# A change to a kernel

A Trainium2 kernel in Tile. Each change is traced through the code before it is run; then its result is given, and at the end why.

## The reference

~~~python
import math
import jax, jax.numpy as jnp
from jax import lax
import numpy as np
D_MODEL = 1024
BATCH = 1
SEQ = 512
DEPTH = 2
N_A = DEPTH // 2
N_B = DEPTH - N_A
POOL_WINDOWS = (2, 4, 8, 16)
N_POOL_GROUPS = len(POOL_WINDOWS)
GROUP_CH = D_MODEL // N_POOL_GROUPS
HEAD_DIM = 64
N_Q_HEADS = D_MODEL // HEAD_DIM
N_KV_HEADS = 4
Q_PER_KV = N_Q_HEADS // N_KV_HEADS
WINDOW = 128
BLOCK = 128
ROPE_THETA = 10000.0
ATTN_SCALE = 1.0 / math.sqrt(HEAD_DIM)
NEG_INF = -1e30
D_FF = 2816
CONV_WIDTH = 3
RMS_EPS = 1e-6
kernel_name = "yoco_pool_swa_sink_hybrid"
def rms_norm(x, g):
    xf = x.astype(jnp.float32)
    y = xf * lax.rsqrt(jnp.mean(xf * xf, axis=-1, keepdims=True) + RMS_EPS)
    return (y * g.astype(jnp.float32)).astype(x.dtype)
def pool_mixer(h, w_pool, scale):
    B, S, D = h.shape
    hf = h.astype(jnp.float32)
    csum = jnp.concatenate([jnp.zeros((B, 1, D), jnp.float32), jnp.cumsum(hf, axis=1)], axis=1)
    t = jnp.arange(1, S + 1)
    diffs = []
    for gi, w in enumerate(POOL_WINDOWS):
        sl = slice(gi * GROUP_CH, (gi + 1) * GROUP_CH)
        lo = jnp.maximum(t - w, 0)
        cnt = jnp.minimum(t, w).astype(jnp.float32)
        mean = (csum[:, 1:, sl] - csum[:, lo, sl]) / cnt[None, :, None]
        diffs.append(mean - hf[..., sl])
    d = jnp.stack(diffs, axis=2).astype(h.dtype)
    y = jnp.einsum('bsgc,gcd->bsgd', d, w_pool).reshape(B, S, D)
    return y * scale
def conv_glu_ffn(h, w_in, conv_w, conv_b, w_out):
    S = h.shape[1]
    u = h @ w_in
    up = jnp.pad(u, ((0, 0), (CONV_WIDTH - 1, 0), (0, 0)))
    u = sum(conv_w[k] * up[:, k:k + S] for k in range(CONV_WIDTH)) + conv_b
    gate, val = jnp.split(u, 2, axis=-1)
    return (jax.nn.gelu(gate, approximate=True) * val) @ w_out
def rope(x, cos, sin):
    xf = x.astype(jnp.float32)
    x1, x2 = jnp.split(xf, 2, axis=-1)
    return jnp.concatenate([x1 * cos - x2 * sin, x2 * cos + x1 * sin], axis=-1).astype(x.dtype)
def rope_tables(positions):
    inv_freq = 1.0 / (ROPE_THETA ** (jnp.arange(0, HEAD_DIM, 2, dtype=jnp.float32) / HEAD_DIM))
    ang = positions.astype(jnp.float32)[..., None] * inv_freq
    return jnp.cos(ang)[:, :, None, :], jnp.sin(ang)[:, :, None, :]
def band_blocks(t):
    B, S = t.shape[:2]
    nb = S // BLOCK
    tb = t.reshape(B, nb, BLOCK, N_KV_HEADS, HEAD_DIM)
    prev = jnp.pad(tb, ((0, 0), (1, 0), (0, 0), (0, 0), (0, 0)))[:, :-1]
    return jnp.concatenate([prev, tb], axis=2).astype(jnp.float32)
def swa_sink_attention(q, kk, vv, sinks):
    B, S = q.shape[:2]
    nb = S // BLOCK
    qb = q.reshape(B, nb, BLOCK, N_KV_HEADS, Q_PER_KV, HEAD_DIM).astype(jnp.float32) * ATTN_SCALE
    s = jnp.einsum('bnqhgd,bnkhd->bnhgqk', qb, kk)
    qi = jnp.arange(BLOCK)[:, None]
    kj = jnp.arange(2 * BLOCK)[None, :]
    rel = BLOCK + qi - kj
    blk = jnp.arange(nb)[:, None, None]
    valid = (rel >= 0) & (rel < WINDOW) & (blk * BLOCK + kj - BLOCK >= 0)
    s = jnp.where(valid[None, :, None, None], s, NEG_INF)
    sink = sinks.astype(jnp.float32).reshape(N_KV_HEADS, Q_PER_KV)[None, None, :, :, None, None]
    m = jnp.maximum(jnp.max(s, axis=-1, keepdims=True), sink)
    p = jnp.exp(s - m)
    denom = jnp.sum(p, axis=-1) + jnp.exp(sink - m)[..., 0]
    o = jnp.einsum('bnhgqk,bnkhd->bnhgqd', p, vv) / denom[..., None]
    o = o.transpose(0, 1, 4, 2, 3, 5).reshape(B, S, N_Q_HEADS * HEAD_DIM)
    return o.astype(q.dtype)
def setup_inputs(seed: int = 0) -> dict:
    key = jax.random.key(seed)
    ks = jax.random.split(key, 20)
    f32 = jnp.float32
    D, F = D_MODEL, D_FF
    HQD, HKVD = N_Q_HEADS * HEAD_DIM, N_KV_HEADS * HEAD_DIM
    def gain(k, shape):
        return 1.0 + 0.05 * jax.random.normal(k, shape, f32)
    x = jax.random.normal(ks[0], (BATCH, SEQ, D), f32)
    positions = jnp.broadcast_to(jnp.arange(SEQ, dtype=jnp.int32)[None, :], (BATCH, SEQ))
    return {
        "x": x,
        "positions": positions,
        "mix_pre_g": gain(ks[1], (DEPTH, D)),
        "mix_post_g": gain(ks[2], (DEPTH, D)),
        "pool_w": jax.random.normal(ks[3], (N_A, N_POOL_GROUPS, GROUP_CH, GROUP_CH), f32) * GROUP_CH ** -0.5,
        "pool_scale": 1.0 + 0.1 * jax.random.normal(ks[4], (N_A, D), f32),
        "kv_norm_g": gain(ks[5], (D,)),
        "w_kv": jax.random.normal(ks[6], (D, 2 * HKVD), f32) * D ** -0.5,
        "w_q": jax.random.normal(ks[7], (N_B, D, HQD), f32) * D ** -0.5,
        "w_o": jax.random.normal(ks[8], (N_B, HQD, D), f32) * HQD ** -0.5,
        "sinks": jax.random.normal(ks[9], (N_B, N_Q_HEADS), f32),
        "ffn_pre_g": gain(ks[10], (DEPTH, D)),
        "ffn_post_g": gain(ks[11], (DEPTH, D)),
        "ffn_w_in": jax.random.normal(ks[12], (DEPTH, D, 2 * F), f32) * D ** -0.5,
        "ffn_conv_w": jax.random.normal(ks[13], (DEPTH, CONV_WIDTH, 2 * F), f32) * CONV_WIDTH ** -0.5,
        "ffn_conv_b": 0.01 * jax.random.normal(ks[14], (DEPTH, 2 * F), f32),
        "ffn_w_out": jax.random.normal(ks[15], (DEPTH, F, D), f32) * F ** -0.5,
    }
def reference(x, positions, mix_pre_g, mix_post_g, pool_w, pool_scale, kv_norm_g, w_kv,
              w_q, w_o, sinks, ffn_pre_g, ffn_post_g, ffn_w_in, ffn_conv_w, ffn_conv_b, ffn_w_out):
    B, S, D = x.shape
    cos, sin = rope_tables(positions)
    kk = vv = None
    for layer in range(DEPTH):
        h = rms_norm(x, mix_pre_g[layer])
        if layer < N_A:
            m = pool_mixer(h, pool_w[layer], pool_scale[layer])
        else:
            if layer == N_A:
                hkv = rms_norm(x, kv_norm_g)
                kv = (hkv @ w_kv).reshape(B, S, 2, N_KV_HEADS, HEAD_DIM)
                k_shared = rope(kv[:, :, 0], cos, sin)
                kk, vv = band_blocks(k_shared), band_blocks(kv[:, :, 1])
            j = layer - N_A
            q = rope((h @ w_q[j]).reshape(B, S, N_Q_HEADS, HEAD_DIM), cos, sin)
            m = swa_sink_attention(q, kk, vv, sinks[j]) @ w_o[j]
        x = x + rms_norm(m, mix_post_g[layer])
        f = conv_glu_ffn(rms_norm(x, ffn_pre_g[layer]), ffn_w_in[layer], ffn_conv_w[layer],
                         ffn_conv_b[layer], ffn_w_out[layer])
        x = x + rms_norm(f, ffn_post_g[layer])
    return x
_drawn_inputs = setup_inputs
def setup_inputs(seed=0):
    import zlib
    import numpy as np
    out = dict(_drawn_inputs(seed))
    spreads = {}
    factors = {'sinks': 2.681, 'ffn_conv_b': 3.54}
    for name, (base, spread) in spreads.items():
        noise = np.random.default_rng([zlib.crc32(name.encode()), seed]).standard_normal(out[name].shape)
        drawn = base * np.exp(spread * noise) if base else spread * noise
        out[name] = __import__('jax').numpy.asarray(drawn.astype(out[name].dtype))
    for name, factor in factors.items():
        out[name] = (out[name] * factor).astype(out[name].dtype)
    return out
~~~

## The kernel

This version passes the check below.

~~~python
import math
from contextlib import ExitStack
import numpy as np
import concourse.bass as bass
import concourse.tile as tile
from concourse import mybir
F32 = mybir.dt.float32
F32R = mybir.dt.float32r
I32 = mybir.dt.int32
AF = mybir.ActivationFunctionType
ALU = mybir.AluOpType
PSUM = bass.MemoryType.PSUM
P = 128
S = 512
D = 1024
NB = S // P
KC = D // P
FF = 2816
NF = FF // P
NH = 16
NKV = 4
HD = 64
WINDOWS = (2, 4, 8, 16)
EPS = 1e-6
SCALE = 1.0 / math.sqrt(HD)
NEG = -1e30
THETA = 10000.0
U_POOL = 0
U_IN = (1, 44)
U_OUT = (23, 66)
U_K, U_V, U_Q, U_O = 34, 35, 36, 40
N_UNITS = 77
N_SLOTS = 4
C_ID = 0
C_GAIN = 128
C_LATE = C_GAIN + 24
C_MASK = C_LATE
C_FREQ = C_MASK + 256
C_CONV = C_FREQ + 32
C_END = C_CONV + 2 * 44 * 4
EDGE = max(WINDOWS)
TWO_PI = 2.0 * math.pi
MAGIC = 12582912.0
def _pieces(v, bits, n):
    out = []
    for _ in range(n - 1):
        q = 2.0 ** (math.floor(math.log2(v)) + 1 - bits)
        c = math.floor(v / q) * q
        out.append(c)
        v -= c
    out.append(float(np.float32(v)))
    return out
def build(nc, tc, ctx, a, out):
    ctx_mix = ExitStack()
    pw = ctx.enter_context(tc.tile_pool(name="pw", bufs=N_SLOTS))
    pc = ctx.enter_context(tc.tile_pool(name="pc", bufs=1))
    ps = ctx.enter_context(tc.tile_pool(name="ps", bufs=8, space=PSUM))
    def bank(name):
        return ps.tile([P, 512], F32, tag="ps", name=name)
    warm = pc.tile([P, P], F32, tag="t4", name="warm", bufs=3)
    nc.vector.memset(warm, 1.0)
    row = pc.tile([P, D], F32, tag="bc", name="row", bufs=2)
    nc.vector.memset(row, 0.0)
    nc.sync.dma_start(row[0:1], a["pool_scale"])
    x = [pc.tile([P, D], F32, tag="x", name=f"x{b}", bufs=4) for b in range(NB)]
    for h in range(2):
        nc.sync.dma_start(x[0][:, h * 512 : (h + 1) * 512], a["x"][0][:, h * 512 : (h + 1) * 512])
    cst = pc.tile([P, C_END], F32, tag="cst", name="cst")
    nc.sync.dma_start(cst[:, :C_LATE], a["cst"][:, :C_LATE])
    ident = cst[:, C_ID : C_ID + P]
    mask = cst[:, C_MASK : C_MASK + 256]
    freq = cst[:, C_FREQ : C_FREQ + 32]
    def gain_col(which, kc):
        o = C_GAIN + which * KC + kc
        return cst[:, o : o + 1]
    def conv_col(l, ch, k):
        o = C_CONV + (l * 44 + ch) * 4 + k
        return cst[:, o : o + 1]
    mhalf = pc.tile([P, 1], F32, tag="mhalf", name="mhalf")
    nc.gpsimd.memset(mhalf, -0.5)
    raws, slots = {}, {}
    def load(i):
        if i in raws or i >= N_UNITS:
            return
        r = pw.tile([P, 2048], F32, tag="raw", name=f"raw{i}", bufs=2)
        nc.sync.dma_start(r, a["ws"][i])
        raws[i] = r
    def scale(i, q):
        load(i)
        o = C_GAIN + (1 if i >= U_Q else 2) * KC + 2 * q
        r3 = raws[i][:, q * 512 : (q + 1) * 512].rearrange("p (k c) -> p k c", k=2)
        nc.gpsimd.tensor_tensor(r3, r3, cst[:, o : o + 2].unsqueeze(2).to_broadcast([P, 2, 256]), ALU.mult)
    deferred = []
    def piece(i, q, low=None, defer=False):
        if q == 0:
            load(i)
            slots[i] = (pw.tile([P, 2048], F32R, tag="wh", name=f"wh{i}"), pw.tile([P, 2048], F32R, tag="wl", name=f"wl{i}"))
        s = slice(q * 512, (q + 1) * 512)
        r, hi, lo = raws[i][:, s], slots[i][0][:, s], slots[i][1][:, s]
        nc.scalar.copy(hi, r)
        def rest():
            (low or nc.vector).tensor_tensor(lo, r, hi.bitcast(F32), ALU.subtract)
            if q == 3:
                for k in (1, 2):
                    load(i + k)
        if defer:
            deferred.append(rest)
        else:
            rest()
    def split(i):
        if i in slots or i >= N_UNITS:
            return
        load(i)
        r = raws[i]
        if U_K <= i < U_O:
            for q in range(4):
                scale(i, q)
            for q in range(4):
                piece(i, q)
            return
        hi = pw.tile([P, 2048], F32R, tag="wh", name=f"wh{i}")
        lo = pw.tile([P, 2048], F32R, tag="wl", name=f"wl{i}")
        for h in range(2):
            s = slice(h * 1024, (h + 1) * 1024)
            nc.scalar.copy(hi[:, s], r[:, s])
            nc.vector.tensor_tensor(lo[:, s], r[:, s], hi[:, s].bitcast(F32), ALU.subtract)
        slots[i] = (hi, lo)
        for k in (1, 2):
            load(i + k)
    def ahead(i):
        for k in range(i, i + N_SLOTS):
            split(k)
    def bcast_row(ap, name):
        t = pc.tile([P, D], F32, tag="bc", name=name, bufs=2)
        nc.sync.dma_start(t, ap.partition_broadcast(P))
        return t
    def rstd_of(src, junk, name):
        ss = pc.tile([P, 4], F32, tag="ss", name=f"ss_{name}", bufs=6)
        for h in range(2):
            nc.scalar.activation(junk[:, h * 512 : (h + 1) * 512], src[h], AF.Square, scale=1.0 / math.sqrt(D),
                                 accum_out=ss[:, h : h + 1])
        nc.gpsimd.tensor_scalar(ss[:, 0:1], ss[:, 0:1], EPS, None, ALU.add)
        nc.gpsimd.tensor_tensor(ss[:, 2:3], ss[:, 0:1], ss[:, 1:2], ALU.add)
        nc.gpsimd.tensor_tensor(ss[:, 3:4], ss[:, 2:3], mhalf, ALU.pow)
        return ss[:, 3:4]
    def halves(t):
        return [t[:, h * 512 : (h + 1) * 512] for h in range(2)]
    def post_norm(b, acc, grow, name, store=None):
        t = pc.tile([P, D], F32, tag="t4", name=f"pt_{name}{b}", bufs=3)
        r = rstd_of(acc, t, f"p_{name}{b}")
        gs, ts_, xs = halves(grow), halves(t), halves(x[b])
        for h in range(2):
            nc.vector.tensor_tensor(ts_[h], acc[h], gs[h], ALU.mult)
        for h in range(2):
            nc.vector.scalar_tensor_tensor(xs[h], ts_[h], r, xs[h], ALU.mult, ALU.add)
            if store is not None:
                nc.sync.dma_start(store[b][:, h * 512 : (h + 1) * 512], xs[h])
    def pre_norm(b, grow, name):
        xn = pc.tile([P, D], F32, tag="t4", name=f"xn_{name}{b}", bufs=3)
        r = rstd_of(halves(x[b]), xn, f"n_{name}{b}")
        for h in range(2):
            o, i = halves(xn)[h], halves(x[b])[h]
            if grow is None:
                nc.vector.tensor_scalar(o, i, r, None, ALU.mult)
            else:
                nc.vector.scalar_tensor_tensor(o, i, r, halves(grow)[h], ALU.mult, ALU.mult)
        return xn
    def new_xT(name):
        h = pc.tile([P, NB, KC, P], F32R, tag="xTh", name=f"xTh_{name}")
        l = pc.tile([P, NB, KC, P], F32R, tag="xTl", name=f"xTl_{name}")
        return h, l
    def transpose_in(b, xn, xT, name):
        for h in range(2):
            pt = bank(f"tr_{name}{b}{h}")
            for k in range(4):
                kc = h * 4 + k
                nc.tensor.transpose(pt[:, k * P : (k + 1) * P], xn[:, kc * P : (kc + 1) * P], ident)
            hi = xT[0][:, b, h * 4 : (h + 1) * 4, :].rearrange("p k t -> p (k t)")
            lo = xT[1][:, b, h * 4 : (h + 1) * 4, :].rearrange("p k t -> p (k t)")
            nc.scalar.copy(hi, pt)
            nc.vector.tensor_tensor(lo, pt, hi.bitcast(F32), ALU.subtract)
    def mm3(acc, ah, al, bh, bl, first, last):
        nc.tensor.matmul(acc, ah, bh, start=first, stop=False)
        nc.tensor.matmul(acc, ah, bl, start=False, stop=False)
        nc.tensor.matmul(acc, al, bh, start=False, stop=last)
    xT = new_xT("f0")
    pm = ctx_mix.enter_context(tc.tile_pool(name="mix", bufs=1, reuse_waits="tile"))
    band = pm.tile([P, 4, 2 * P + EDGE], F32, tag="band", name="band")
    nc.sync.dma_start(band, a["band"])
    nc.sync.dma_start(x[1], a["x"][1])
    load(U_POOL)
    nc.sync.dma_start(x[2], a["x"][2])
    nc.sync.dma_start(x[3], a["x"][3])
    post_row = bcast_row(a["mix_post_g"][0], "mpost0")
    load(U_IN[0])
    pre_row = bcast_row(a["ffn_pre_g"][0], "fpre0")
    load(U_IN[0] + 1)
    nc.sync.dma_start(cst[:, C_LATE:], a["cst"][:, C_LATE:])
    scale_row = [bank(f"scale_row{h}") for h in range(2)]
    scratch = bank("scratch")
    def keep_busy(n):
        for _ in range(n):
            nc.tensor.matmul(scratch[:, :P], warm, warm, start=True, stop=True)
    keep_busy(13)
    wp = pm.tile([P, 8, 256], F32, tag="wp", name="wp")
    xns, xnf = {}, {}
    def mix_norm(b):
        xm = pm.tile([P, D], F32, tag="xm", name=f"xm{b}", bufs=NB)
        r = rstd_of(halves(x[b]), xm, f"m{b}")
        for h in range(2):
            nc.vector.tensor_scalar(halves(xm)[h], halves(x[b])[h], r, None, ALU.mult)
        xns[b] = xm
    def mix_weights():
        pr = raws[U_POOL]
        for c in range(8):
            g = c // 2
            nc.vector.scalar_tensor_tensor(wp[:, c, :], pr[:, c * 256 : (c + 1) * 256], gain_col(0, c),
                                           scale_row[g // 2][:, (g % 2) * 256 : (g % 2 + 1) * 256], ALU.mult, ALU.mult)
    def mix_pool(b):
        d = pm.tile([P, D], F32, tag="d", name=f"d{b}", bufs=2)
        for h in range(2):
            pd = bank(f"pd{b}{h}")
            for k in range(4):
                c = h * 4 + k
                g = c // 2
                cs = slice(c * P, (c + 1) * P)
                o = pd[:, k * P : (k + 1) * P]
                if b == 0:
                    nc.tensor.matmul(o, xns[b][:, cs], band[:, g, P + EDGE :], start=True, stop=True)
                else:
                    nc.tensor.matmul(o, xns[b][:, cs], band[:, g, :P], start=True, stop=False)
                    nc.tensor.matmul(o[:, :EDGE], xns[b - 1][:, cs], band[:, g, P : P + EDGE], start=False, stop=True)
            nc.scalar.copy(d[:, h * 512 : (h + 1) * 512], pd)
        return d
    def mix_map(b, d):
        acc = [bank(f"my{b}{h}") for h in range(2)]
        for g in range(4):
            o = acc[g // 2][:, (g % 2) * 256 : (g % 2) * 256 + 256]
            for k in range(2):
                c = g * 2 + k
                nc.tensor.matmul(o, d[:, c * P : (c + 1) * P], wp[:, c, :], start=k == 0, stop=k == 1)
        return acc
    def mix_post(b, acc):
        post_norm(b, acc, post_row, "m0")
    def mix_pre(b):
        xnf[b] = pre_norm(b, pre_row, "f0")
    def mix_T(b):
        transpose_in(b, xnf[b], xT, "f0")
    def low(i, q):
        piece(i, q, nc.gpsimd)
    u0, u1 = U_IN[0], U_IN[0] + 1
    mix_norm(0)
    mix_norm(1)
    d0 = mix_pool(0)
    for h in range(2):
        nc.tensor.matmul(scale_row[h], warm, row[:, h * 512 : (h + 1) * 512], start=True, stop=True)
    mix_weights()
    mix_norm(2)
    d1 = mix_pool(1)
    mix_norm(3)
    acc0 = mix_map(0, d0)
    mix_post(0, acc0)
    acc1 = mix_map(1, d1)
    low(u0, 0)
    mix_pre(0)
    low(u0, 1)
    mix_post(1, acc1)
    d2 = mix_pool(2)
    low(u0, 2)
    mix_T(0)
    mix_pre(1)
    low(u0, 3)
    acc2 = mix_map(2, d2)
    low(u1, 0)
    mix_post(2, acc2)
    d3 = mix_pool(3)
    mix_T(1)
    low(u1, 1)
    mix_pre(2)
    low(u1, 2)
    acc3 = mix_map(3, d3)
    mix_post(3, acc3)
    low(u1, 3)
    mix_pre(3)
    def start0():
        yield 0, (0, 2)
        mix_T(2)
        yield 1, (0, 2), (0,)
        mix_T(3)
        ctx_mix.close()
        yield 1, (0, 2), (1,)
        ahead(U_IN[0])
        rope_tables()
        yield 0, (2, 4)
        yield 1, (2, 4)
    sin_t = pc.tile([P, NB, 32], F32, tag="sin", name="sin_t")
    cos_t = pc.tile([P, NB, 32], F32, tag="cos", name="cos_t")
    def rope_tables():
        posi = pc.tile([P, NB], I32, tag="posi", name="posi")
        nc.sync.dma_start(posi, a["pos"])
        posf = pc.tile([P, NB], F32, tag="posf", name="posf")
        nc.vector.tensor_copy(posf, posi)
        rp = pc.tile([P, 4, NB, 32], F32, tag="t4", name="rope_tmp", bufs=3)
        ang, n, nh, r = (rp[:, i] for i in range(4))
        for b in range(NB):
            nc.vector.tensor_scalar(ang[:, b, :], freq, posf[:, b : b + 1], None, ALU.mult)
        nc.vector.tensor_scalar(n, ang, 1.0 / TWO_PI, MAGIC, ALU.mult, ALU.add)
        nc.vector.tensor_scalar(n, n, MAGIC, None, ALU.subtract)
        nc.vector.tensor_scalar(nh, n, 2.0 ** -11, MAGIC, ALU.mult, ALU.add)
        nc.vector.tensor_scalar(nh, nh, MAGIC, 2.0 ** 11, ALU.subtract, ALU.mult)
        nc.vector.tensor_tensor(n, n, nh, ALU.subtract)
        pieces = _pieces(TWO_PI, 11, 4)
        src = ang
        for c in pieces:
            nc.vector.scalar_tensor_tensor(r, nh, -c, src, ALU.mult, ALU.add)
            src = r
        for c in pieces:
            nc.vector.scalar_tensor_tensor(r, n, -c, r, ALU.mult, ALU.add)
        pi_f = 3.1415925
        nc.vector.tensor_scalar(r, r, pi_f, -pi_f, ALU.min, ALU.max)
        nc.scalar.activation(sin_t, r, AF.Sin)
        nc.vector.scalar_tensor_tensor(ang, r, -1.0, r, ALU.mult, ALU.max)
        nc.vector.tensor_scalar(ang, ang, -1.0, math.pi / 2, ALU.mult, ALU.add)
        nc.scalar.activation(cos_t, ang, AF.Sin)
    def up(l, xT, j, accs, blks, sides=(0, 1)):
        hi, lo = slots[U_IN[l] + j]
        hi4 = hi.rearrange("p (k s c) -> p k s c", k=KC, s=2)
        lo4 = lo.rearrange("p (k s c) -> p k s c", k=KC, s=2)
        if j not in accs:
            accs[j] = [bank(f"u{l}_{j}_{s}") for s in range(2)]
        b0, b1 = blks
        for s in sides:
            o = accs[j][s][:, b0 * P : b1 * P].rearrange("p (b t) -> p b t", t=P)
            for k in range(KC):
                mm3(o, hi4[:, k, s, :], lo4[:, k, s, :],
                    xT[0][:, b0:b1, k, :], xT[1][:, b0:b1, k, :], k == 0, k == KC - 1)
    def ffn_start(l, xT, parts):
        accs = {}
        for j, *part in parts:
            up(l, xT, j, accs, *part)
        return accs
    def ffn(l, xT, accs, post_row, then):
        with tc.tile_pool(name=f"ffn{l}", bufs=1, reuse_waits="tile") as pf:
            g32 = pf.tile([P, NF, S], F32, tag="g32", name=f"g32_{l}")
            def conv(u, ch, name):
                t = pf.tile([P, S], F32, tag="t" + name, name=f"t{name}_{l}_{ch}", bufs=2)
                nc.scalar.activation(t, u, AF.Identity, bias=conv_col(l, ch, 3), scale=conv_col(l, ch, 2))
                nc.vector.scalar_tensor_tensor(t[:, 1:], u[:, : S - 1], conv_col(l, ch, 1), t[:, 1:], ALU.mult, ALU.add)
                nc.vector.scalar_tensor_tensor(t[:, 2:], u[:, : S - 2], conv_col(l, ch, 0), t[:, 2:], ALU.mult, ALU.add)
                return t
            def act(j):
                tg = conv(accs[j][0], j, "g")
                nc.scalar.activation(tg, tg, AF.Gelu_apprx_tanh)
                tv = conv(accs[j][1], NF + j, "v")
                nc.vector.tensor_tensor(g32[:, j, :], tg, tv, ALU.mult)
            gs = {}
            def gsplit(f):
                if f in gs or f >= NF:
                    return
                h = pf.tile([P, S], F32R, tag="gh", name=f"gh_{l}_{f}", bufs=4)
                o = pf.tile([P, S], F32R, tag="gl", name=f"gl_{l}_{f}", bufs=4)
                nc.scalar.copy(h, g32[:, f, :])
                nc.vector.tensor_tensor(o, g32[:, f, :], h.bitcast(F32), ALU.subtract)
                gs[f] = (h, o)
            for j in range(NF):
                if j >= len(accs):
                    up(l, xT, j, accs, (0, NB))
                if j == NF - 1:
                    for f in range(3):
                        gsplit(f)
                act(j)
                ahead(U_IN[l] + j)
            acc = {}
            def down(f, b, h):
                hi, lo = slots[U_OUT[l] + f // 2]
                hi3 = hi.rearrange("p (f n) -> p f n", f=2)
                lo3 = lo.rearrange("p (f n) -> p f n", f=2)
                if b not in acc:
                    acc[b] = [bank(f"dn{l}_{b}_{i}") for i in range(2)]
                gh, gl = gs[f]
                bs = slice(b * P, (b + 1) * P)
                ns = slice(h * 512, (h + 1) * 512)
                mm3(acc[b][h], gh[:, bs], gl[:, bs], hi3[:, f % 2, ns], lo3[:, f % 2, ns], f == 0, f == NF - 1)
            NT = 4
            for f in range(NF - NT):
                gsplit(f + 3)
                for b in range(NB):
                    for h in range(2):
                        down(f, b, h)
                ahead(U_OUT[l] + f // 2)
            gsplit(NF - 1)
            ahead(U_OUT[l] + (NF - NT) // 2)
            xn = {}
            for b in range(NB):
                for h in range(2):
                    for f in range(NF - NT, NF):
                        down(f, b, h)
                post_norm(b, acc[b], post_row, f"f{l}", None if then else out)
                if then:
                    if b > 0:
                        to_attention(b - 1, xn[b - 1])
                    xn[b] = pre_norm(b, None, "a")
        return xn
    accs = ffn_start(0, xT, start0())
    post_row = bcast_row(a["ffn_post_g"][0], "fpost0")
    nxt = {}
    def to_attention(b, xn):
        if "xT" not in nxt:
            nxt["xT"] = new_xT("a")
        transpose_in(b, xn, nxt["xT"], "a")
    xna = ffn(0, xT, accs, post_row, True)
    xTa = nxt["xT"]
    with tc.tile_pool(name="att", bufs=1, reuse_waits="tile") as pa:
        kT = [pa.tile([P, NKV, S], F32R, tag=f"kT{i}", name=f"kT{i}") for i in range(2)]
        V = [pa.tile([P, NB, 256], F32R, tag=f"V{i}", name=f"V{i}") for i in range(2)]
        sink = pa.tile([P, NH], F32, tag="sink", name="sink")
        nc.sync.dma_start(sink, a["sinks"][0].partition_broadcast(P))
        nsink = pa.tile([P, NH], F32, tag="nsink", name="nsink")
        nc.gpsimd.tensor_scalar(nsink, sink, -1.0, None, ALU.mult)
        def proj(u, b, name):
            hi, lo = slots[u]
            hi3 = hi.rearrange("p (k c) -> p k c", k=KC)
            lo3 = lo.rearrange("p (k c) -> p k c", k=KC)
            acc = bank(name)
            for k in range(KC):
                mm3(acc[:, 0:256], xTa[0][:, b, k, :], xTa[1][:, b, k, :], hi3[:, k, :], lo3[:, k, :], k == 0, k == KC - 1)
            return acc
        def rotate(acc, b, name):
            q4 = acc[:, 0:256].rearrange("p (h s c) -> p h s c", h=4, s=2)
            A = pa.tile([P, 4, 2, 32], F32, tag="rA", name=f"rA_{name}", bufs=2)
            B = pa.tile([P, 4, 2, 32], F32, tag="rB", name=f"rB_{name}", bufs=2)
            q8 = acc[:, 0:256].rearrange("p (h c) -> p h c", c=32)
            cb = cos_t[:, b, :].unsqueeze(1).to_broadcast([P, 8, 32])
            sb = sin_t[:, b, :].unsqueeze(1).to_broadcast([P, 8, 32])
            nc.vector.tensor_tensor(A.rearrange("p h s c -> p (h s) c"), q8, cb, ALU.mult)
            nc.vector.tensor_tensor(B.rearrange("p h s c -> p (h s) c"), q8, sb, ALU.mult)
            nc.gpsimd.tensor_tensor(A[:, :, 0, :], A[:, :, 0, :], B[:, :, 1, :], ALU.subtract)
            nc.gpsimd.tensor_tensor(A[:, :, 1, :], A[:, :, 1, :], B[:, :, 0, :], ALU.add)
            return A.rearrange("p h s c -> p h (s c)")
        def k_block(b):
            R = rotate(proj(U_K, b, f"kp{b}"), b, f"k{b}")
            st = pa.tile([P, 4, 2, HD], F32, tag="st", name=f"kst{b}", bufs=3)
            nc.scalar.copy(st, R.unsqueeze(2).to_broadcast([P, 4, 2, HD]))
            return st
        def k_T(b, st):
            pt = bank(f"kt{b}")
            for h in range(4):
                nc.tensor.transpose(pt[:, h * P : (h + 1) * P], st[:, h, :, :].rearrange("p s c -> p (s c)"), ident)
            hi, lo = (kT[i][:, :, b * P : (b + 1) * P] for i in range(2))
            pv = pt.rearrange("p (h t) -> p h t", h=4)
            nc.scalar.copy(hi, pv)
            nc.vector.tensor_tensor(lo, pv, hi.bitcast(F32), ALU.subtract)
        def v_block(b):
            acc = proj(U_V, b, f"vp{b}")
            nc.scalar.copy(V[0][:, b, :], acc[:, 0:256])
            nc.vector.tensor_tensor(V[1][:, b, :], acc[:, 0:256], V[0][:, b, :].bitcast(F32), ALU.subtract)
        def q_proj(g, b):
            return proj(U_Q + g, b, f"qp{g}{b}")
        def q_parts(g, b, R):
            st = pa.tile([P, 4, 2, HD], F32R, tag="st", name=f"qst{g}{b}", bufs=3)
            nc.scalar.copy(st[:, :, 0, :], R)
            return st
        def q_low(st, R):
            nc.gpsimd.tensor_tensor(st[:, :, 1, :], R, st[:, :, 0, :].bitcast(F32), ALU.subtract)
        def q_T(g, b, st):
            pt = bank(f"qt{g}{b}")
            for h in range(4):
                nc.tensor.transpose(pt[:, h * P : (h + 1) * P],
                                    st[:, h, :, :].rearrange("p s c -> p (s c)").bitcast(F32), ident)
            qT = pa.tile([P, 512], F32R, tag="qT", name=f"qT{g}{b}", bufs=2)
            nc.scalar.copy(qT, pt)
            return qT
        def scores(g, b, qT, between):
            nk = 1 if b == 0 else 2
            w = nk * P
            ks = slice((b + 1 - nk) * P, (b + 1) * P)
            mk_ = mask[:, 256 - w :]
            Pt = pc.tile([P, 4, 256], F32, tag="t4", name=f"P{g}{b}", bufs=3)
            st = pa.tile([P, 3, 4], F32, tag="stat", name=f"stat{g}{b}", bufs=3)
            nm, dn, ex = st[:, 0, :], st[:, 1, :], st[:, 2, :]
            sps = [bank(f"s{g}{b}{hp}") for hp in range(2)]
            for hp in range(2):
                sp = sps[hp]
                for i in range(2):
                    h = hp * 2 + i
                    o = sp[:, i * 256 : i * 256 + w]
                    q = qT[:, h * P : (h + 1) * P]
                    nc.tensor.matmul(o, q, kT[0][:, g, ks], start=True, stop=False)
                    nc.tensor.matmul(o, q, kT[1][:, g, ks], start=False, stop=True)
            for hp in range(2):
                sp = sps[hp]
                if hp == 1:
                    between()
                for i in range(2):
                    h = hp * 2 + i
                    hh = g * 4 + h
                    nc.vector.tensor_tensor_reduce(
                        out=Pt[:, h, 0:w], in0=sp[:, i * 256 : i * 256 + w], in1=mk_, scale=-SCALE,
                        scalar=nsink[:, hh : hh + 1], op0=ALU.add, op1=ALU.min, accum_out=nm[:, h : h + 1])
                    nc.scalar.activation(Pt[:, h, 0:w], Pt[:, h, 0:w], AF.Exp, bias=nm[:, h : h + 1],
                                         scale=-1.0, accum_out=dn[:, h : h + 1])
            nc.gpsimd.tensor_tensor(ex, nm, sink[:, g * 4 : g * 4 + 4], ALU.add)
            return Pt, st, w
        def sink_exp(st):
            nc.scalar.activation(st[:, 2, :], st[:, 2, :], AF.Exp)
        def add_sink(st):
            nc.gpsimd.tensor_tensor(st[:, 1, :], st[:, 1, :], st[:, 2, :], ALU.add)
        def normalise(Pt, st, w):
            dn = st[:, 1, :]
            nc.vector.reciprocal(dn, dn)
            for h in range(4):
                eng = nc.gpsimd if h == 3 else nc.vector
                eng.tensor_scalar(Pt[:, h, 0:w], Pt[:, h, 0:w], dn[:, h : h + 1], None, ALU.mult)
        def p_T(g, b, Pt):
            nk = 1 if b == 0 else 2
            res = []
            for i in range(nk):
                pt = bank(f"pT{g}{b}{i}")
                for h in range(4):
                    nc.tensor.transpose(pt[:, h * P : (h + 1) * P], Pt[:, h, i * P : (i + 1) * P], ident)
                hi = pa.tile([P, 512], F32R, tag="PTh", name=f"PTh{g}{b}{i}", bufs=4)
                lo = pa.tile([P, 512], F32R, tag="PTl", name=f"PTl{g}{b}{i}", bufs=4)
                nc.scalar.copy(hi, pt)
                nc.vector.tensor_tensor(lo, pt, hi.bitcast(F32), ALU.subtract)
                res.append((hi, lo))
            return res
        o32 = {}
        def pv(g, b, PT):
            nk = len(PT)
            acc = bank(f"pv{g}{b}")
            cs = slice((g // 2) * P, (g // 2 + 1) * P)
            for i in range(nk):
                kb = b + 1 - nk + i
                mm3(acc, V[0][:, kb, cs], V[1][:, kb, cs], PT[i][0], PT[i][1], i == 0, i == nk - 1)
            key = (g // 2, b)
            if key not in o32:
                o32[key] = pa.tile([P, 512], F32, tag="o32", name=f"o32_{g // 2}{b}", bufs=8)
            rs = slice((g % 2) * HD, (g % 2 + 1) * HD)
            nc.scalar.copy(o32[key][rs], acc[rs])
        kst = {}
        to_attention(2, xna[2])
        kst[0] = k_block(0)
        kst[1] = k_block(1)
        to_attention(3, xna[3])
        v_block(0)
        k_T(0, kst[0])
        v_block(1)
        k_T(1, kst[1])
        split(U_Q)
        tab = pa.tile([P, 1], F32, tag="tab", name="tab")
        nc.scalar.activation(tab, mhalf, AF.Exp)
        kst[2] = k_block(2)
        v_block(2)
        split(U_Q + 1)
        kst[3] = k_block(3)
        v_block(3)
        acc, xnf = {}, {}
        def o_split(pair, b):
            t = o32[pair, b]
            if pair:
                hi, lo = (pa.tile([P, 512], F32R, tag=n, name=f"{n}o{b}", bufs=4) for n in ("PTh", "PTl"))
            else:
                hl = pc.tile([P, D], F32R, tag="bc", name=f"o_parts{b}", bufs=2)
                hi, lo = halves(hl)
            nc.scalar.copy(hi, t)
            nc.vector.tensor_tensor(lo, t, hi.bitcast(F32), ALU.subtract)
            return hi, lo
        def o_proj(pair, b, o, hs=(0, 1)):
            hi, lo = o
            for h in hs:
                if pair == 0:
                    acc.setdefault(b, []).append(bank(f"op{b}{h}"))
                for i in range(4):
                    wh, wl = slots[U_O + pair * 2 + i // 2]
                    ns = slice((i % 2) * 1024 + h * 512, (i % 2) * 1024 + (h + 1) * 512)
                    mm3(acc[b][h], hi[:, i * P : (i + 1) * P], lo[:, i * P : (i + 1) * P], wh[:, ns], wl[:, ns],
                        pair == 0 and i == 0, pair == 1 and i == 3)
        steps = [(g, b) for g in range(NKV) for b in range(NB)]
        rot, qst, qTs, Ps, PTs = {}, {}, {}, {}, {}
        n_s = len(steps)
        todo = [[(U_Q + 2 + i // 4, i % 4)] for i in range(8)]
        todo += [[(U_O + i // 2, i % 2 * 2), (U_O + i // 2, i % 2 * 2 + 1)] for i in range(8)]
        fill = {n_s - 1: (1, 1), n_s: (2, 0), n_s + 1: (2, 1)}
        fill_late = {n_s - 3: [(0, 0), (0, 1)], n_s - 2: [(1, 0)], n_s + 2: [(3, 0), (3, 1)]}
        early = {n_s - 6: 0, n_s - 5: 1, n_s - 2: 2, n_s: 3}
        os = {}
        def q_rot(i):
            g, b = steps[i]
            return rotate(rot[i], b, f"q{g}{b}")
        rot[0] = q_proj(*steps[0])
        R = q_rot(0)
        qst[0] = q_parts(*steps[0], R)
        q_low(qst[0], R)
        rot[1] = q_proj(*steps[1])
        R = q_rot(1)
        qst[1] = q_parts(*steps[1], R)
        q_low(qst[1], R)
        rot[2] = q_proj(*steps[2])
        qTs[0] = q_T(*steps[0], qst[0])
        k_T(2, kst[2])
        k_T(3, kst[3])
        scale(*todo[0][0])
        for i in range(n_s + 3):
            if i + 2 < n_s:
                R = q_rot(i + 2)
            if i < n_s:
                for k, t in enumerate(todo[i]):
                    piece(*t, nc.gpsimd if k and i < n_s - 3 else nc.vector, defer=True)
                def between():
                    if i + 1 < n_s:
                        qTs[i + 1] = q_T(*steps[i + 1], qst[i + 1])
                    if i + 2 < n_s:
                        qst[i + 2] = q_parts(*steps[i + 2], R)
                Ps[i] = scores(*steps[i], qTs[i], between)
            if 0 <= i - 1 < n_s:
                add_sink(Ps[i - 1][1])
            if i + 1 < n_s and todo[i + 1][0][0] < U_O:
                scale(*todo[i + 1][0])
            if i + 2 < n_s:
                q_low(qst[i + 2], R)
            if 0 <= i - 1 < n_s:
                normalise(*Ps[i - 1])
            if i < n_s:
                deferred.pop(0)()
            if 0 <= i - 2 < n_s:
                PTs[i - 2] = p_T(*steps[i - 2], Ps[i - 2][0])
            if i < n_s:
                sink_exp(Ps[i][1])
            if i in early:
                os[0, early[i]] = o_split(0, early[i])
            if i in fill:
                o_proj(0, fill[i][0], os[0, fill[i][0]], (fill[i][1],))
            if 0 <= i - 3 < n_s:
                pv(*steps[i - 3], PTs[i - 3])
            if i + 3 < n_s:
                rot[i + 3] = q_proj(*steps[i + 3])
            for b, h in fill_late.get(i, ()):
                o_proj(0, b, os[0, b], (h,))
            while deferred:
                deferred.pop(0)()
        post_row = bcast_row(a["mix_post_g"][1], "mpost1")
        pre_row = bcast_row(a["ffn_pre_g"][1], "fpre1")
        xT = new_xT("f1")
        for b in range(NB):
            os[1, b] = o_split(1, b)
        u0, u1 = U_IN[1], U_IN[1] + 1
        for b in range(NB):
            u = (u0, u1)[b // 2]
            o_proj(1, b, os[1, b])
            post_norm(b, acc[b], post_row, "m1")
            low(u, b % 2 * 2)
            if b > 0:
                transpose_in(b - 1, xnf[b - 1], xT, "f1")
            xnf[b] = pre_norm(b, pre_row, "f1")
            low(u, b % 2 * 2 + 1)
    def start1():
        transpose_in(2, xnf[2], xT, "f1")
        yield 0, (0, 2)
        transpose_in(3, xnf[3], xT, "f1")
        ahead(U_IN[1])
        yield 1, (0, 2)
        yield 0, (2, 4)
        yield 1, (2, 4)
    post_row = bcast_row(a["ffn_post_g"][1], "fpost1")
    accs = ffn_start(1, xT, start1())
    ffn(1, xT, accs, post_row, False)
def _band():
    s = np.arange(P)[:, None]
    t = np.arange(P)[None, :]
    out = []
    for w in WINDOWS:
        inside = (s <= t) & (s > t - w)
        diag = np.where(inside, 1.0 / w, 0.0) - (s == t)
        sub = np.where(s - P > t - w, 1.0 / w, 0.0)
        first = np.where(inside, 1.0 / np.minimum(t + 1, w), 0.0) - (s == t)
        out.append(np.concatenate([diag, sub[:, :EDGE], first], axis=1))
    return np.stack(out, axis=1).astype(np.float32)
def _constants():
    qi = np.arange(P)[:, None]
    kj = np.arange(2 * P)[None, :]
    rel = P + qi - kj
    mask = np.where((rel >= 0) & (rel < P), 0.0, NEG).astype(np.float32)
    freq = np.float32(1.0) / np.power(np.float32(THETA), np.arange(0, HD, 2, dtype=np.float32) / np.float32(HD))
    freq = np.broadcast_to(freq.astype(np.float32), (P, HD // 2))
    return np.eye(P, dtype=np.float32), mask, freq
def _layout(i):
    def cols(v):
        return v.reshape(KC, P).T
    conv = np.concatenate([i["ffn_conv_w"], i["ffn_conv_b"][:, None]], axis=1)
    conv = conv.reshape(2, 4, 2 * NF, P).transpose(3, 0, 2, 1).reshape(P, -1)
    ident, mask, freq = _constants()
    gains = [cols(i["mix_pre_g"][0]), cols(i["mix_pre_g"][1]), cols(i["kv_norm_g"])]
    cst = np.concatenate([ident] + gains + [mask, freq, conv], axis=1)
    def w_in(l):
        return i["ffn_w_in"][l].reshape(KC, P, 2, NF, P).transpose(3, 1, 0, 2, 4).reshape(NF, P, 2048)
    def w_out(l):
        return i["ffn_w_out"][l].reshape(NF // 2, 2, P, D).transpose(0, 2, 1, 3).reshape(NF // 2, P, 2048)
    def rows(w):
        return w.reshape(KC, P, -1, 256).transpose(2, 1, 0, 3).reshape(-1, P, 2048)
    w_o = i["w_o"][0].reshape(2, 2, 4, HD, D).transpose(0, 2, 1, 3, 4).reshape(4, 2, P, D)
    w_o = w_o.transpose(0, 2, 1, 3).reshape(4, P, 2048)
    pool = i["pool_w"][0].reshape(8, P, 256).transpose(1, 0, 2).reshape(1, P, 2048)
    ws = np.concatenate([pool, w_in(0), w_out(0), rows(i["w_kv"]), rows(i["w_q"][0]), w_o, w_in(1), w_out(1)])
    return {
        "x": i["x"].reshape(NB, P, D),
        "pos": i["positions"].reshape(NB, P).T,
        "cst": cst,
        "band": _band(),
        "ws": ws,
        "pool_scale": i["pool_scale"],
        "mix_post_g": i["mix_post_g"],
        "ffn_pre_g": i["ffn_pre_g"],
        "ffn_post_g": i["ffn_post_g"],
        "sinks": i["sinks"],
    }
ORDERED = {mybir.EngineType.PE, mybir.EngineType.Activation, mybir.EngineType.DVE, mybir.EngineType.Pool}
def kernel(**inputs):
    import concourse.bacc as bacc
    from concourse.bass_utils import run_bass_kernel_spmd
    nc = bacc.Bacc("TRN2", target_bir_lowering=False, num_devices=1, dynamic_dma_scratch_size=1024)
    arrays, aps = {}, {}
    for name, v in _layout({k: np.asarray(v) for k, v in inputs.items()}).items():
        v = np.ascontiguousarray(v)
        arrays[f"in_{name}_dram"] = v
        aps[name] = nc.dram_tensor(f"in_{name}_dram", v.shape, mybir.dt.from_np(v.dtype), kind="ExternalInput").ap()
    out = nc.dram_tensor("out_0_dram", (NB, P, D), F32, kind="ExternalOutput").ap()
    with tile.TileContext(nc, schedule_with_timeline_sim=True) as tc:
        with ExitStack() as ctx, tc.manual_schedule(engines=ORDERED):
            build(nc, tc, ctx, aps, out)
    r = run_bass_kernel_spmd(nc, [arrays], core_ids=[0])
    return np.asarray(r.results[0]["out_0_dram"]).reshape(1, S, D)
~~~

## The check

Each version is built for the chip and then run in the instruction-level simulator with its race detector on. The run must end, and the outputs must be finite and agree with the reference within bounds. A version can fail by a data race, a semaphore race, a deadlock, NaN or inf, wrong values, a read of memory that it has not written, or a refusal by the build. The simulator fills memory that was never written with NaN and refuses most reads of bytes that still belong to an earlier tile. Tile gives a tile its slot at its first write; tiles of one tag take their slots in the order in which the code first writes them, while other ready work may be reordered; a deadlock over slots is found when the kernel is built.

## Change 1, to the kernel above

~~~diff
--- before.py
+++ after.py
@@ -39,6 +39,7 @@
 C_CONV = C_FREQ + 32
 C_END = C_CONV + 2 * 44 * 4
 EDGE = max(WINDOWS)
+STEP = P - EDGE
 TWO_PI = 2.0 * math.pi
 MAGIC = 12582912.0
 def _pieces(v, bits, n):
@@ -185,14 +186,23 @@
         nc.tensor.matmul(acc, al, bh, start=False, stop=last)
     xT = new_xT("f0")
     pm = ctx_mix.enter_context(tc.tile_pool(name="mix", bufs=1, reuse_waits="tile"))
-    band = pm.tile([P, 4, 2 * P + EDGE], F32, tag="band", name="band")
-    nc.sync.dma_start(band, a["band"])
-    nc.sync.dma_start(x[1], a["x"][1])
+    band = pm.tile([P, 4, P + STEP], F32, tag="band", name="band")
+    nc.sync.dma_start(band[:, :, :P], a["band"][:, :, :P])
+    rows = a["x"].rearrange("b p d -> (b p) d")
+    tiles = [x[0]] + [pm.tile([P, D], F32, tag="xo", name=f"xo{k}", bufs=3) for k in (1, 2, 3)] + [x[3]]
+    spans = [(0, 0, P)] + [(EDGE, STEP * k + EDGE, STEP) for k in (1, 2, 3)] + [(4 * STEP + EDGE - S + P, 4 * STEP + EDGE, S - 4 * STEP - EDGE)]
+    def load_tile(k):
+        nc.sync.dma_start(tiles[k], rows[STEP * k : STEP * k + P])
+    load_tile(1)
+    nc.sync.dma_start(band[:, :, P:], a["band"][:, :, P:])
     load(U_POOL)
-    nc.sync.dma_start(x[2], a["x"][2])
+    load_tile(2)
+    load_tile(3)
     nc.sync.dma_start(x[3], a["x"][3])
     post_row = bcast_row(a["mix_post_g"][0], "mpost0")
+    nc.sync.dma_start(x[1], a["x"][1])
     load(U_IN[0])
+    nc.sync.dma_start(x[2], a["x"][2])
     pre_row = bcast_row(a["ffn_pre_g"][0], "fpre0")
     load(U_IN[0] + 1)
     nc.sync.dma_start(cst[:, C_LATE:], a["cst"][:, C_LATE:])
@@ -204,41 +214,36 @@
     keep_busy(13)
     wp = pm.tile([P, 8, 256], F32, tag="wp", name="wp")
     xns, xnf = {}, {}
-    def mix_norm(b):
-        xm = pm.tile([P, D], F32, tag="xm", name=f"xm{b}", bufs=NB)
-        r = rstd_of(halves(x[b]), xm, f"m{b}")
+    def mix_norm(k):
+        xm = pm.tile([P, D], F32, tag="xm", name=f"xm{k}", bufs=3)
+        r = rstd_of(halves(tiles[k]), xm, f"m{k}")
         for h in range(2):
-            nc.vector.tensor_scalar(halves(xm)[h], halves(x[b])[h], r, None, ALU.mult)
-        xns[b] = xm
+            nc.vector.tensor_scalar(halves(xm)[h], halves(tiles[k])[h], r, None, ALU.mult)
+        xns[k] = xm
     def mix_weights():
         pr = raws[U_POOL]
         for c in range(8):
             g = c // 2
             nc.vector.scalar_tensor_tensor(wp[:, c, :], pr[:, c * 256 : (c + 1) * 256], gain_col(0, c),
                                            scale_row[g // 2][:, (g % 2) * 256 : (g % 2 + 1) * 256], ALU.mult, ALU.mult)
-    def mix_pool(b):
-        d = pm.tile([P, D], F32, tag="d", name=f"d{b}", bufs=2)
+    d = pm.tile([P, 8, S], F32, tag="d", name="d")
+    def mix_pool(k):
+        col, t, n = spans[k]
+        col += P - EDGE if k else 0
         for h in range(2):
-            pd = bank(f"pd{b}{h}")
-            for k in range(4):
-                c = h * 4 + k
-                g = c // 2
-                cs = slice(c * P, (c + 1) * P)
-                o = pd[:, k * P : (k + 1) * P]
-                if b == 0:
-                    nc.tensor.matmul(o, xns[b][:, cs], band[:, g, P + EDGE :], start=True, stop=True)
-                else:
-                    nc.tensor.matmul(o, xns[b][:, cs], band[:, g, :P], start=True, stop=False)
-                    nc.tensor.matmul(o[:, :EDGE], xns[b - 1][:, cs], band[:, g, P : P + EDGE], start=False, stop=True)
-            nc.scalar.copy(d[:, h * 512 : (h + 1) * 512], pd)
-        return d
-    def mix_map(b, d):
+            pd = bank(f"pd{k}{h}")
+            for c in range(4):
+                cc = h * 4 + c
+                nc.tensor.matmul(pd[:, c * n : (c + 1) * n], xns[k][:, cc * P : (cc + 1) * P],
+                                 band[:, cc // 2, col : col + n], start=True, stop=True)
+            nc.scalar.copy(d[:, h * 4 : (h + 1) * 4, t : t + n], pd[:, : 4 * n].rearrange("p (c t) -> p c t", c=4))
+    def mix_map(b):
         acc = [bank(f"my{b}{h}") for h in range(2)]
         for g in range(4):
             o = acc[g // 2][:, (g % 2) * 256 : (g % 2) * 256 + 256]
             for k in range(2):
                 c = g * 2 + k
-                nc.tensor.matmul(o, d[:, c * P : (c + 1) * P], wp[:, c, :], start=k == 0, stop=k == 1)
+                nc.tensor.matmul(o, d[:, c, b * P : (b + 1) * P], wp[:, c, :], start=k == 0, stop=k == 1)
         return acc
     def mix_post(b, acc):
         post_norm(b, acc, post_row, "m0")
@@ -251,34 +256,36 @@
     u0, u1 = U_IN[0], U_IN[0] + 1
     mix_norm(0)
     mix_norm(1)
-    d0 = mix_pool(0)
+    mix_pool(0)
     for h in range(2):
         nc.tensor.matmul(scale_row[h], warm, row[:, h * 512 : (h + 1) * 512], start=True, stop=True)
     mix_weights()
     mix_norm(2)
-    d1 = mix_pool(1)
+    mix_pool(1)
     mix_norm(3)
-    acc0 = mix_map(0, d0)
+    acc0 = mix_map(0)
     mix_post(0, acc0)
-    acc1 = mix_map(1, d1)
+    mix_pool(2)
+    mix_norm(4)
+    acc1 = mix_map(1)
     low(u0, 0)
     mix_pre(0)
     low(u0, 1)
     mix_post(1, acc1)
-    d2 = mix_pool(2)
+    mix_pool(3)
     low(u0, 2)
     mix_T(0)
     mix_pre(1)
     low(u0, 3)
-    acc2 = mix_map(2, d2)
+    acc2 = mix_map(2)
     low(u1, 0)
     mix_post(2, acc2)
-    d3 = mix_pool(3)
+    mix_pool(4)
     mix_T(1)
     low(u1, 1)
     mix_pre(2)
     low(u1, 2)
-    acc3 = mix_map(3, d3)
+    acc3 = mix_map(3)
     mix_post(3, acc3)
     low(u1, 3)
     mix_pre(3)
@@ -670,10 +677,9 @@
     out = []
     for w in WINDOWS:
         inside = (s <= t) & (s > t - w)
-        diag = np.where(inside, 1.0 / w, 0.0) - (s == t)
-        sub = np.where(s - P > t - w, 1.0 / w, 0.0)
         first = np.where(inside, 1.0 / np.minimum(t + 1, w), 0.0) - (s == t)
-        out.append(np.concatenate([diag, sub[:, :EDGE], first], axis=1))
+        later = np.where(inside, 1.0 / w, 0.0) - (s == t)
+        out.append(np.concatenate([first, later[:, EDGE:]], axis=1))
     return np.stack(out, axis=1).astype(np.float32)
 def _constants():
     qi = np.arange(P)[:, None]
~~~

### Trace

1. The hunks, in order.
- `STEP = P - EDGE` = 112.
- `band` becomes [128, 4, 240], loaded by two DMAs. New tag `xo` (bufs=3) in pool `mix`. New lists `tiles` and `spans`. The loads of `x[1]` and `x[2]` move later.
- `mix_norm(k)` reads `tiles[k]`; tag `xm` drops from 4 slots to 3, with five tiles.
- `d` becomes one tile [128, 8, 512]. `mix_pool(k)` issues one matmul per chunk into `pd[:, c*n:(c+1)*n]` and copies to `d[..., t:t+n]`. `mix_map(b)` reads `d[:, c, b*P:(b+1)*P]`.
- The call order gains `mix_norm(4)` and `mix_pool(4)`; pools 2 and 3 move earlier.
- `_band` returns `first` (128 columns) followed by `later[:, EDGE:]` (112 columns).

2. Spans. k=0: (0, 0, 128). k=1: (16, 128, 112). k=2: (16, 240, 112). k=3: (16, 352, 112). k=4: 448+16-512+128 = 80, t = 464, n = 512-448-16 = 48. Tokens 0..127, 128..239, 240..351, 352..463, 464..511 cover the sequence once.

3. Band columns. `col += P - EDGE if k else 0` parses as `(P - EDGE) if k else 0`. For k=1..3, col = 128 and the slice is 128:240, which is `later` for local t = 16..127. Tile k holds rows 112k..112k+127, so local 16 is token 112k+16 = t. For k=4, col = 192, slice 192:240; band column 128+j is local 16+j, so j = 64..111 gives local 80..127 of `x[3]` (rows 384..511), tokens 464..511. Is the window inside the tile? The widest needs s > t-16, so s ≥ 1 at local 16. All these tokens have a full count w. For k=0, `first` holds the short counts. The slices end at 240, the tile's width, and group `cc // 2` is right for 256 channels.

4. Loads. `rows[336:464]` is the last `load_tile`, inside 512. The `(b p)` merge is over a contiguous DRAM tensor. Three `xo` tiles have three slots. Both band parts are written by DMA before `mix_pool` reads them. `x[1]` and `x[2]` are now first read in `mix_post(1)` and `mix_post(2)`, after their DMAs are traced.

5. Is `x[3]` or `x[0]` normalised after the residual update? `mix_norm(0)` is first of all; `mix_norm(4)` reads `x[3]` well ahead of `mix_post(3, acc3)`, and Tile orders that write after the read. Both see the original input.

6. Reads of `d`. `mix_map(0)` needs tokens 0..127: pool 0. `mix_map(1)` needs 128..255: pools 1 and 2, and `mix_pool(2)` precedes `acc1 = mix_map(1)`. `mix_map(2)` needs 256..383: pools 2 and 3, with `mix_pool(3)` ahead of it. `mix_map(3)` needs 384..511: pools 3 and 4, with `mix_pool(4)` ahead. The copy reads `pd[:, :4*n]`: 512, 448 or 192 columns, exactly those written. Each matmul has `start=True, stop=True`. The Trainium skill, PSUM — Partial Sum Buffer, says such a matmul clears the written-bits of the bank and leaves the data, so the four neighbours in a bank survive. The fp32 operands sit in SBUF, ScalarE reads PSUM and writes SBUF: legal.

7. Slots of `xm`, with engines in traced order (`manual_schedule(engines=ORDERED)`). xm0, xm1, xm2 take the three slots. xm3 is first written by ScalarE in `mix_norm(3)`; xm0's only readers are the matmuls of `mix_pool(0)`, traced earlier. xm4 needs a slot in `mix_norm(4)`; xm1 was freed by `mix_pool(1)`, xm2 by `mix_pool(2)`, both earlier. The removed read of `xns[b - 1]` is what makes three slots enough.

8. PSUM banks, 8 slots. First writes: scratch, pd00, pd01, scale_row0/1, pd10, pd11, my00, my01, pd20, pd21, my10, my11, pd30, pd31, tr00, tr01, my20, my21, pd40, pd41, tr10, tr11, my30, my31. Each pd is freed by the copy traced right after it, scale_row by `mix_weights`, my0x by `mix_post(0)` before pd20. While pd30/pd31 are written, my10/my11 have already had `mix_post(1)` traced. At most about four banks are held across a call, so no allocation waits on a later instruction.

9. Sync queue order. `post_row` takes the second `bc` slot. `pre_row` needs the slot of `row`, freed by the `scale_row` matmuls, which follow `mix_pool(0)` on TensorE; that needs `x[0]`, `cst[:, :C_LATE]` and `band[:, :, :P]`, all traced earlier. `load(U_IN[0] + 1)` needs raw0's slot, freed by `mix_weights`, which needs only earlier loads. `x[1]` and `x[2]` are traced before both blocking DMAs, and no cycle forms. Tag `ss` has 6 slots; each is released by the VectorE ops of the same call.

10. SBUF per partition, in bytes. Pool `pw`: raw 2×8192, wh 4×8192, wl 4×8192 = 81920. Pool `pc`: t4 12288, bc 8192, x 16384, cst 792×4 = 3168, xTh 16384, xTl 16384, sin and cos 1024, plus mhalf, six ss, posi, posf under 300: about 74100 unpadded. Together about 156000. Old `mix`: band 4×272×4 = 4352, wp 8192, xm 16384, d 8192 = 37120. New `mix`: band 3840, xo 12288, wp 8192, xm 12288, d 16384 = 52992, growth 15872. Total about 209000. The Trainium skill, SBUF — State Buffer, gives 224 KiB = 229376 active, about 208 KiB = 212992 after a 16 KiB scratch; the code sets `dynamic_dma_scratch_size=1024`.

11. Is 209000 near the limit? The FFN pool is a check from the code: g32 22×2048 = 45056, tg and tv 8192, gh and gl 16384 = 69632, on the same `pw` and `pc`. That total is about 225700 and it builds, so the limit is near 228000. The new `mix` is 16640 bytes smaller than the FFN pool. `ctx_mix.close()` runs in `start0`, before the FFN pool opens, so the two never add up. `sin_t` and `cos_t` are declared in `pc` while `mix` is open, as part of the `pc` sum above. Space holds.

12. Numerics. Each pooled value is now one fp32 contraction over 128 rows; the sum has the same terms. The overlap rows are normalised twice from the same inputs by the same instructions. The local `rows` in `build` does not touch the `rows` helper of `_layout`.

13. Weighing. No fault was found: indices tile the sequence, slots free before they are needed, space fits. The riskiest new access is `mix_map(1)` reading `d[:, c, 128:256]`, which straddles two spans; it is closed by `mix_pool(2)` being traced before `acc1 = mix_map(1)`. Next is xm4's slot, closed by `mix_pool(1)`. The version should pass.

Verdict before the run: it passes the check (chance of passing: 88 in 100).

### Result

The version passed the check.

## Why change 1 passed

A near version gave wrong values:

~~~text
output 0 (1, 512, 1024): relative error 3.383e-01 (under 2e-2 is asked for); farthest at (0, 511, 361): -2.697403907775879 for 8.961204528808594
~~~

From that version to this one:

~~~diff
--- before.py
+++ after.py
@@ -191,5 +191,5 @@
     rows = a["x"].rearrange("b p d -> (b p) d")
     tiles = [x[0]] + [pm.tile([P, D], F32, tag="xo", name=f"xo{k}", bufs=3) for k in (1, 2, 3)] + [x[3]]
-    spans = [(0, 0, P)] + [(EDGE, STEP * k + EDGE, STEP) for k in (1, 2, 3)] + [(4 * STEP + P - S, 4 * STEP + EDGE, S - 4 * STEP - EDGE)]
+    spans = [(0, 0, P)] + [(EDGE, STEP * k + EDGE, STEP) for k in (1, 2, 3)] + [(4 * STEP + EDGE - S + P, 4 * STEP + EDGE, S - 4 * STEP - EDGE)]
     def load_tile(k):
         nc.sync.dma_start(tiles[k], rows[STEP * k : STEP * k + P])
~~~

Of the four spans after the first, the last is the only one that does not start at local 16. `tiles[4]` is `x[3]`, rows 384..511, and its span writes tokens 464..511 of `d` (t = 464, n = 48). Token 464 is local row 80.

The rule comes from the code: `_band` puts `later[:, EDGE:]` after 128 columns of `first`, so band column 128+j is local position 16+j. The entry `4 * STEP + EDGE - S + P` gives 80. `col += P - EDGE` makes it 192, and the slice 192:240 is local 80..127, tokens 464..511.

The near version has `4 * STEP + P - S` = 64, so col = 176 and the slice 176:224 is local 64..111, tokens 448..495. The copy still lands at `t : t + n` = 464:512, so each of the last 48 tokens receives the pooled difference of the token 16 places earlier. The slice lies inside the 240 loaded columns, so nothing unwritten is read and the values stay finite.

The message fits: relative error 3.383e-01, farthest at (0, 511, 361). Token 511 is one of the 48, and its column of `d` held the pooled difference of token 495. The message names no instruction. Neither version was run on a chip (not run).

The trace in hindsight. Steps 2 and 3 decided it: 80, column 192, local 80..127.

Step 7 is false in "The removed read of `xns[b - 1]` is what makes three slots enough". `mix_pool(1)` precedes `mix_norm(3)` and `mix_pool(2)` precedes `mix_norm(4)`, so xm0 and xm1 would be free even with that read.

Step 9 is false in "that needs `x[0]`, `cst[:, :C_LATE]`". Neither `mix_pool(0)` nor the `scale_row` matmuls read `cst`; `mix_weights` does.

Step 11's "limit is near 228000" was a guess. The building FFN pool shows only a limit of at least 225508 bytes, which suffices, and the pass settles space.

Step 13 ranked `mix_map(1)` riskiest; the near run broke at the last span's column.

To carry over. When a sequence is retiled into overlapping tiles and the last tile starts at a different row, work out in numbers that its band column (first output token minus the tile's first row, plus the band's shift) names the same token as the destination offset.
